# A change to a kernel

A Trainium2 kernel in Tile. Each change is traced through the code before it is run; then its result is given, and at the end why.

## The inputs

From the reference program:

~~~python
D_MODEL = 2048
BATCH = 1
SEQ = 256
DEPTH = 2
MOBA_WIDTH = D_MODEL // 2
MOBA_HEAD_DIM = 64
MOBA_HEADS = MOBA_WIDTH // MOBA_HEAD_DIM
MOBA_BLOCK = 256
MOBA_TOPK = 3
MOBA_Q_CHUNK = 16
ROPE_THETA = 500000.0
ROPE_DIM = MOBA_HEAD_DIM // 4
GMLP_WIDTH = D_MODEL - MOBA_WIDTH
GMLP_CHUNK = 128
GMLP_GROUP_DIM = 128
GMLP_GROUPS = GMLP_WIDTH // GMLP_GROUP_DIM
GMLP_LN_EPS = 1e-5
EVEN_IN_WIDTH = 3 * MOBA_WIDTH + 2 * GMLP_WIDTH
RWKV_HEAD_DIM = 64
RWKV_HEADS = D_MODEL // RWKV_HEAD_DIM
DECAY_LORA = 96
AAA_LORA = 96
MV_LORA = 64
GATE_LORA = 256
RWKV_GN_EPS = 64e-5
D_FF = ((8 * D_MODEL // 3 + 255) // 256) * 256
CONV_WIDTH = 3
NORM_EPS = 1e-6
N_EVEN = (DEPTH + 1) // 2
N_ODD = DEPTH // 2
N_VRES = max(N_ODD - 1, 0)
kernel_name = 'hybrid_moba_gmlp_rwkv7_convffn'
_first_inputs = setup_inputs
_narrow_inputs = setup_inputs
~~~

The reference program's inputs, by name, type and shape:

~~~text
x: float32 [1, 256, 2048]
mix_norm_g: float32 [2, 2048]
ffn_norm_g: float32 [2, 2048]
final_norm_g: float32 [2048]
even_w_in: float32 [1, 2048, 5120]
even_w_out: float32 [1, 2048, 2048]
sgu_ln_g: float32 [1, 1024]
sgu_ln_b: float32 [1, 1024]
sgu_w: float32 [1, 8, 128, 128]
sgu_b: float32 [1, 8, 128]
rwkv_mu: float32 [1, 6, 2048]
rwkv_w_rkv: float32 [1, 3, 2048, 2048]
rwkv_w_o: float32 [1, 2048, 2048]
rwkv_w0: float32 [1, 2048]
rwkv_w1: float32 [1, 2048, 96]
rwkv_w2: float32 [1, 96, 2048]
rwkv_a0: float32 [1, 2048]
rwkv_a1: float32 [1, 2048, 96]
rwkv_a2: float32 [1, 96, 2048]
rwkv_g1: float32 [1, 2048, 256]
rwkv_g2: float32 [1, 256, 2048]
rwkv_k_k: float32 [1, 2048]
rwkv_k_a: float32 [1, 2048]
rwkv_r_k: float32 [1, 2048]
rwkv_gn_g: float32 [1, 2048]
rwkv_gn_b: float32 [1, 2048]
rwkv_v0: float32 [0, 2048]
rwkv_v1: float32 [0, 2048, 64]
rwkv_v2: float32 [0, 64, 2048]
ffn_w_up: float32 [2, 2048, 11264]
ffn_conv_w: float32 [2, 3, 5632]
ffn_conv_b: float32 [2, 5632]
ffn_w_down: float32 [2, 5632, 2048]
~~~

## The kernel

This version passes the check below. Parts that the changes do not touch are left out, as marked.

~~~python
import math
from contextlib import ExitStack
import numpy as np
import concourse.bass as bass
import concourse.tile as tile
from concourse import bass_utils, bacc, mybir
from concourse._compat import with_exitstack
F32 = mybir.dt.float32
F32R = mybir.dt.float32r
AF = mybir.ActivationFunctionType
ALU = mybir.AluOpType
AX = mybir.AxisListType
PSUM = bass.MemoryType.PSUM
P = 128
D = 2048
S = 256
KT = D // P
DFF = 5632
FT = DFF // P
NEG = -1.0e30
VEC = {}
def _vec_layout():
    off = 0
    for name, n in (("mix0", 16), ("ffn0", 16), ("mix1", 16), ("ffn1", 16), ("fin", 16),
                    ("mu", 96), ("w0", 16), ("a0", 16), ("kk", 16), ("ka", 16), ("rk", 16),
                    ("gnb", 16), ("cw0", 132), ("cb0", 44), ("cw1", 132), ("cb1", 44)):
        VEC[name] = off
        off += n
    return off
NVEC = _vec_layout()
CST = {"ident": 0, "cos": 128, "sin": 384, "amask": 640, "tril": 1024}
NCST = 1024 + 128
LEVELS = (2, 4, 8, 16)
# ... lines 34 to 40 stand in the diff
    def __init__(self, ctx, tc, a):
        self.ctx, self.tc, self.nc, self.a = ctx, tc, tc.nc, a
        nc = self.nc
        self.const = ctx.enter_context(tc.tile_pool(name="const", bufs=1))
        self.xpool = ctx.enter_context(tc.tile_pool(name="xpool", bufs=1))
        self.wpool = ctx.enter_context(tc.tile_pool(name="wpool", bufs=1))
        self.spool = ctx.enter_context(tc.tile_pool(name="spool", bufs=1))
        self.ps = ctx.enter_context(tc.tile_pool(name="ps", bufs=1, space=PSUM))
        self.turn = 0
        self.x2 = [self.xpool.tile([P, 2, S], F32, name=f"x{k}") for k in range(KT // 2)]
        self.x = [self.x2[k // 2][:, k % 2] for k in range(KT)]
        self.vec = self.const.tile([P, NVEC], F32, name="vec")
        nc.sync.dma_start(self.vec[:, 0:16], a["vec"][:, 0:16])
        self.ident = self.const.tile([P, 128], F32, name="ident")
        self.mean_col = self.const.tile([P, 1], F32, name="mean_col")
        nc.gpsimd.memset(self.mean_col, 1.0 / D)
        warm = self.spool.tile([P, 1], F32, name="warm")
        nc.scalar.activation(warm, self.mean_col, AF.Gelu)
        self.mhalf = self.const.tile([P, 16], F32, name="mhalf")
        nc.gpsimd.memset(self.mhalf, -0.5)
    def bank(self, tag):
        return self.ps.tile([P, 512], F32, name=tag, bufs=BANKS[tag])
    def dense_bank(self):
        self.turn += 1
        return self.bank(TURNS[self.turn % len(TURNS)])
    def v(self, name, i=0, n=1):
        o = VEC[name] + i
        return self.vec[:, o:o + n]
# ... lines 69 to 75 stand in the diff
        for h in halves:
            nc.scalar.copy(hi[h], raw[h])
        for h in halves:
            nc.vector.tensor_sub(lo[h], raw[h], hi[h])
        return hi, lo
    def feed(self, blocks, pieces):
        nc = self.nc
        for src in blocks:
            n = src.shape[-1]
            raw = self.wpool.tile([P, 1024], F32, name="w_raw", bufs=4)
            nc.sync.dma_start(raw[:, :n], src)
            hi = self.wpool.tile([P, 1024], F32R, name="w_hi", bufs=3)
# ... lines 88 to 94 stand in the diff
                yield
    def dense_f(self, xc, o, sub=2, n=None):
        nc = self.nc
        n = n or len(xc)
        for k in range(n):
            if k % 8 == 0:
                kn = min(8, n - k)
                self.fneed += (kn + 3) // 4
            if k % sub == 0:
                self.fneed += 1
                while self.fdone < self.fneed + AHEAD and next(self.feeder, self) is not self:
                    self.fdone += 1
                if k % 8 == 0:
                    hi, lo = self.fed.pop(0)
            j = k % 8 * P
            h, l = hi[:, j:j + P], lo[:, j:j + P]
# ... lines 111 to 117 left out
    def dense_ag(self, src, xc, ps, mw=P, sub=None, n=None):
# ... lines 119 to 122 left out
        load = lambda k0: self.load_w(src[:, k0 * w:min(k0 + step, n) * w], (min(k0 + step, n) - k0) * w)
        nxt = load(0)
        for k0 in range(0, n, step):
            kn = min(step, n - k0)
            hi, lo = nxt
            for k in range(k0, k0 + kn):
                if k == k0 + kn - 1 and k0 + kn < n:
                    nxt = load(k0 + kn)
                for i, o in enumerate(ps):
                    j = (k - k0) * w + i * mw
                    h, l = hi[:, j:j + mw], lo[:, j:j + mw]
                    xh, xl = xc[k][:, 0:S], xc[k][:, S:2 * S]
                    if o.shape[-1] == S:
# ... lines 136 to 146 left out
    def dense_a(self, src, xc, mw=P, ms=1, two=True):
        ps = [self.dense_bank()[:mw, 0:S * (1 + two)] for _ in range(ms)]
        for _ in self.dense_ag(src, xc, ps, mw):
            pass
        return ps
    def fold(self, out, o):
        t = self.spool.tile([P, S], F32, name="half", bufs=2)[:o.shape[0]]
        self.nc.scalar.copy(t, o[:, S:2 * S])
        self.nc.vector.tensor_add(out, o[:, 0:S], t)
    def accumulate(self, m, o):
        for h in range(0, o.shape[-1], S):
            self.nc.vector.tensor_add(self.x[m], o[:, h:h + S], self.x[m])
    def dense_bg(self, src, xc, ps, pre=lambda k: None, one=0):
        nc = self.nc
        n = KT
        def load(k0):
            pre(k0)
            cut = 1 if k0 < one else 2
            return [self.load_w(src[:, k * 512:(k + cut) * 512], 512 * cut) for k in range(k0, k0 + 2, cut)]
# ... lines 166 to 181 left out
    def dense_b(self, src, xc, pre=lambda k: None, one=0):
        ps = [self.dense_bank() for _ in range(2)]
        for _ in self.dense_bg(src, xc, ps, pre, one):
# ... lines 185 to 191 left out
    def norm_square(self, k):
        nc = self.nc
        sq = self.spool.tile([P, S], F32, name="sq", bufs=2)
        nc.scalar.activation(sq, self.x[k], AF.Square)
        if k == KT - 1:
            self.nlast = sq
        elif k == 0:
            self.nacc = self.spool.tile([P, S], F32, name="sqacc")
            nc.gpsimd.tensor_scalar_add(self.nacc, sq, KT * 1e-6)
        else:
            nc.gpsimd.tensor_add(self.nacc, self.nacc, sq)
    def norm_gain(self, k):
        nc = self.nc
        x, g = self.x[k], self.v(self.ng, k)
        if self.ng == "fin":
            if k % 2 == 0:
                self.nxc.append(self.npool.tile([P, 2, S], F32, name=self.ntag))
            nc.scalar.activation(self.nxc[-1][:, k % 2], x, AF.Identity, scale=g)
        elif self.npool is not None:
            t = self.npool.tile([P, 2 * S], F32R, name=self.ntag)
            nc.scalar.activation(t[:, 0:S], x, AF.Identity, scale=g)
            nc.vector.scalar_tensor_tensor(t[:, S:2 * S], x, g, t[:, 0:S].bitcast(F32),
                                           op0=ALU.mult, op1=ALU.subtract)
            self.nxc.append(t)
# ... lines 216 to 218 left out
    def rsqrt_cols(self, out, src, eps):
        t = self.spool.tile([P, 16], F32, name="rs_tmp", bufs=2)
        n = out.shape[-1]
        self.nc.gpsimd.tensor_scalar_add(t[:, :n], src, eps)
        self.nc.gpsimd.tensor_tensor(out, t[:, :n], self.mhalf[:, :n], op=ALU.pow)
    def norm_end(self):
        nc = self.nc
        ps = self.bank("pa")
        for t in range(2):
            ts_ = slice(t * P, (t + 1) * P)
# ... lines 229 to 233 left out
        nc.gpsimd.tensor_tensor(self.rcol, ms, self.mhalf[:, 0:2], op=ALU.pow)
        self.rb = self.spool.tile([P, S], F32, name="rb", bufs=1)
        pb = self.bank("pa")
        for t in range(2):
            nc.tensor.matmul(pb[:, t * P:(t + 1) * P], self.rcol[:, t:t + 1].to_broadcast([P, P]),
                             self.ident, start=True, stop=True)
        nc.scalar.copy(self.rb, pb[:, 0:S])
        self.pb = pb[:, 0:S]
        return self.nxc
    def split(self, t, src):
        nc = self.nc
        hi, lo = t[:, 0:S], t[:, S:2 * S]
        if len(src.shape) == 3:
            hi, lo = (z.rearrange("p (c t) -> p c t", c=2) for z in (hi, lo))
        nc.scalar.copy(hi, src)
        nc.vector.tensor_sub(lo, src, hi)
    def residual(self, w, xc, ms=1):
        for m in range(0, KT, ms):
            for i, o in enumerate(self.dense_a(w[m // ms], xc, ms=ms, two=len(xc) >= KT and m < KT - 1)):
# ... lines 253 to 258 left out
    def even(self, xcp, ypool, ytag):
        nc, a = self.nc, self.a
        yc = [ypool.tile([P, 2 * S], F32R, name=ytag) for _ in range(KT)]
        with self.tc.tile_pool(name="even", bufs=1) as ev:
# ... lines 263 to 265 left out
            for k in range(KT):
                self.norm_square(k)
            nc.sync.dma_start(self.ident, a["cst"][:, 0:128])
            lnb = ev.tile([P, 3, 1024], F32, name="lnb")
            c2 = ev.tile([P, NCST - 128], F32, name="cst2")
            wsT = ev.tile([P, 8, P], F32, name="wsT")
            cc = lambda n, w: c2[:, CST[n] - 128:CST[n] - 128 + w]
# ... lines 273 to 289 left out
            for b in range(2):
                ps = ps0 if b == 0 else self.dense_b(a["w_evb"][b], xc, consts)
                for t in range(2):
                    gv = ev.tile([P, 4, P], F32, name="gv", bufs=2)
                    nc.scalar.activation(gv.rearrange("p a b -> p (a b)"), ps[t], AF.Gelu,
                                         scale=self.rcol[:, t:t + 1])
                    st = ev.tile([P, 4, 6], F32, name="st", bufs=2)
                    mv = ev.tile([P, 4, 2], F32, name="mv", bufs=2)
                    rs = ev.tile([P, 4], F32, name="rs", bufs=2)
# ... lines 299 to 326 left out
            vt = ev.tile([P, 2, 1024], F32, name="vt")
            for b in range(2):
                ps = self.dense_b(a["w_evb"][2 + b], xc)
                for t in range(2):
                    nc.scalar.activation(vt[:, t, b * 512:(b + 1) * 512], ps[t], AF.Copy,
                                         scale=self.rcol[:, t:t + 1])
# ... lines 333 to 343 left out
    def heads_in(self, p, ev, w):
        nc = self.nc
        q = ev.tile([P, 2, S], F32, name="qk", bufs=3)
        for i in range(2):
# ... lines 348 to 350 left out
                    nc.vector.tensor_add(q[:, 0], q[:, 0], w["qs"][0])
                yield
            raw = ev.tile([P, S], F32, name="qraw", bufs=2)
# ... lines 354 to 356 left out
            for j in range(4):
                src, dst = (slice(32 * b, 32 * b + 32) for b in (j, j ^ 1))
# ... lines 359 to 362 left out
    def heads_scores(self, p, ev, w):
        nc, cc = self.nc, w["cc"]
        q, k = (w[p][:, i] for i in range(2))
        nc.vector.tensor_add(k, k, w["qs"][1])
        yield
        hs = [slice(0, 64), slice(64, 128)]
# ... lines 369 to 392 left out
    def heads_values(self, p, ev, w, yc):
        nc, vt = self.nc, w["vt"]
        hs = [slice(0, 64), slice(64, 128)]
        cols = ((0, slice(0, 128)), (1, slice(128, 384)))
        pTs = []
        for e, mx in zip(*w.pop(p)):
            rc = ev.tile([P, 2], F32, name="src", bufs=2)
# ... lines 400 to 402 left out
            pt = self.bank("pa")
            for i in range(3):
                nc.tensor.transpose(pt[:, i * P:(i + 1) * P], e[:, i * P:(i + 1) * P], self.ident)
            pT = ev.tile([P, 384], F32, name="pT", bufs=2)
            nc.scalar.copy(pT, pt[:, 0:384])
            pTs.append(pT)
            yield
        po = self.bank("pa")
        for h in range(2):
            vs = slice(p * P + 64 * h, p * P + 64 * h + 64)
            nc.tensor.matmul(po[hs[h], 0:256], vt[:, 0, vs], pTs[h][:, 0:256], start=True, stop=False)
            nc.tensor.matmul(po[hs[h], 128:256], vt[:, 1, vs], pTs[h][:, 256:384], start=False, stop=True)
        yield
        self.split(yc[p], po[:, 0:S])
    def ffn(self, l):
        nc, a = self.nc, self.a
        xc, hc = self.nxc, []
        with self.tc.tile_pool(name=f"ffn{l}", bufs=1) as fp:
            for j in range(FT):
# ... lines 422 to 429 left out
                nc.vector.tensor_scalar(cv, gt[:, 0:S], self.v(f"cw{l}", j), self.v(f"cb{l}", j),
                                        op0=ALU.mult, op1=ALU.add)
                for i in (1, 2):
                    nc.vector.scalar_tensor_tensor(cv, gt[:, i:i + S], self.v(f"cw{l}", i * FT + j), cv,
                                                   op0=ALU.mult, op1=ALU.add)
                ou, = self.dense_a(a[f"w_up{l}"][2 * j + 1], xc)
                sg = fp.tile([P, S], F32, name="sg", bufs=2)
                nc.scalar.activation(sg, cv, AF.Silu)
# ... lines 438 to 440 left out
                nc.gpsimd.tensor_mul(up, up, sg)
                t = fp.tile([P, 2 * S], F32R, name="hc", bufs=FT)
                self.split(t, up)
                hc.append(t)
# ... lines 445 to 447 left out
    def final(self, out):
        nc = self.nc
        for k, t in enumerate(self.nxc):
            for h in ((0, 1), (1, 2)) if k == 0 else ((0, 2),):
                e, rb = (nc.gpsimd, self.rb) if k % 3 == 2 else (nc.vector, self.pb)
                v = t[:, h[0]:h[1]]
                e.tensor_mul(v, v, rb.unsqueeze(1).to_broadcast([P, h[1] - h[0], S]))
                nc.sync.dma_start(out[k, :, h[0]:h[1]], v)
    def rwkv(self, xcp):
        nc, a, tc = self.nc, self.a, self.tc
        with ExitStack() as es:
            rp = es.enter_context(tc.tile_pool(name="rw", bufs=1))
# ... lines 460 to 462 left out
            self.cc = lambda n, w, o=0: cr[:, CSR[n] + o:CSR[n] + o + w]
            hv = rp.tile([P, 4, 16], F32, name="hv")
            nc.vector.tensor_scalar_mul(hv[:, 0], self.v("w0", 0, 16), 0.5)
            nc.vector.tensor_scalar_mul(hv[:, 1], self.v("a0", 0, 16), 0.5)
            nc.vector.tensor_scalar_mul(hv[:, 2], self.v("ka", 0, 16), 0.5)
            nc.vector.tensor_scalar(hv[:, 3], hv[:, 2], -1.0, 1.0, op0=ALU.mult, op1=ALU.add)
            self.hv = hv
            vt = rp.tile([P, 2, D], F32, name="vt")
            tl = [rp.tile([P, 2 * S], F32R, name=f"tl{i}") for i in range(2)]
            sg = [rp.tile([P, 2 * S], F32R, name=f"sg{i}") for i in range(2)]
            with tc.tile_pool(name="rwh", bufs=1) as hp:
                hd, xv = [], []
                om = hp.tile([P, 16], F32, name="om")
                nc.vector.tensor_scalar(om, self.v("mu", 48, 16), -1.0, 1.0, op0=ALU.mult, op1=ALU.add)
                def spread(t, m):
                    nc.scalar.copy(t[:, 0:S], m)
                    nc.vector.tensor_sub(t[:, S:2 * S], m, t[:, 0:S])
                for k in range(KT):
                    t = hp.tile([P, 2 * S + 1], F32, name=f"hd{k}")
                    nc.gpsimd.memset(t[:, 0:1], 0.0)
                    hd.append(t)
                def first():
                    for k in range(KT):
                        h, prev = hd[k][:, 1:S + 1], hd[k][:, 0:S]
                        nc.vector.scalar_tensor_tensor(h, self.x[k], self.v("mix1", k), self.pb,
                                                       op0=ALU.mult, op1=ALU.mult)
                        m = hp.tile([P, S], F32, name="mix", bufs=3)
                        nc.scalar.activation(m, h, AF.Identity, scale=om[:, k:k + 1])
                        nc.vector.scalar_tensor_tensor(m, prev, self.v("mu", 48 + k), m,
                                                       op0=ALU.mult, op1=ALU.add)
                        t = xcp.tile([P, 2 * S], F32R, name="xc")
                        spread(t, m)
                        xv.append(t)
                        yield
                def mix(i, k, pool, tag, bufs):
# ... lines 498 to 501 left out
                    nc.vector.scalar_tensor_tensor(m, d[:, S + 1:2 * S + 1], self.v("mu", 16 * i + k),
                                                   d[:, 1:S + 1], op0=ALU.mult, op1=ALU.add)
                    return m
                def mixes(i, out, pool, tag):
                    for k in range(KT):
                        t = pool.tile([P, 2 * S], F32R, name=tag)
                        spread(t, mix(i, k, hp, "mix", 3))
                        out.append(t)
                        yield
                def value(b):
                    ps = [self.dense_bank() for _ in range(2)]
                    yield from self.dense_bg(a["w_v1"][b], xv, ps)
                    for t in range(2):
                        nc.scalar.copy(vt[:, t, b * 512:(b + 1) * 512], ps[t])
                    yield
                def lora(i, src, mw, ms, post):
                    w, ms_, xc = mw * ms, range(ms), []
                    step = 1024 // w // 4 * 4
                    for k in range(LA):
                        xc.append(mix(i, k, hp, "mv", LA))
                        yield
                    ps = [self.bank("sc")[:mw, 0:S] for _ in ms_]
                    for k in range(KT):
                        if k % step == 0:
                            n = min(step, KT - k) * w
                            raw = self.wpool.tile([P, 1024], F32, name="w_raw", bufs=4)
                            nc.sync.dma_start(raw[:, :n], src[:, k * w:k * w + n])
                        for j in ms_:
                            c = k % step * w + j * mw
                            nc.tensor.matmul(ps[j], raw[:, c:c + mw], xc[k], start=k == 0, stop=k == KT - 1)
                        if k % 4 == 3:
                            for q in range(k + LA - 3, min(k + LA + 1, KT)):
                                xc.append(mix(i, q, hp, "mv", LA))
# ... lines 535 to 543 left out
                def post_g(ps):
                    for i, o in enumerate(ps):
                        m = hp.tile([P, S], F32, name="mix", bufs=3)
                        nc.scalar.activation(m, o, AF.Tanh, scale=0.5)
                        nc.vector.tensor_scalar(m, m, 0.5, 0.5, op0=ALU.mult, op1=ALU.add)
                        self.split(sg[i], m)
# ... lines 550 to 555 left out
                lead(f, 4)
                v0 = value(0)
                for k in range(8):
                    lead(f, 2)
                    lead(v0, 1)
                    if k >= 4:
                        lead(lw, 1)
                weave((v0, 1), (value(1), 9), (lw, 17 - 4), (take(mk, 8), 8))
                weave((value(2), 9), (la, 17), (mk, 8))
                v3 = value(3)
                lead(v3, 1)
                weave((v3, 8), (lg, 17), (mr, MR))
            w = dict(xk=xk, xr=xr, vt=vt, tl=tl, sg=sg)
            with tc.tile_pool(name="rws", bufs=1) as sp:
                yc = []
                def part(p0, p1):
                    for p in range(p0, p1):
                        t = mp.tile([P, 2 * S], F32R, name="mx")
                        self.split(t, vt[:, :, p * P:(p + 1) * P])
                        yc.append(t)
                def early(m0, m1):
                    for m in range(m0, m1):
                        o = self.bank("pd")
                        yield from self.dense_f(yc, o)
                        self.accumulate(m, o)
                blocks = [a[n][m][:, j:min(j + 1024, w_)] for n, m_, w_ in (("w_kr", 32, D), ("w_o1", KT, KO * P))
# ... lines 582 to 597 stand in the diff
    def mm3(self, o, wh, wl, t, start, stop):
        xh, xl = t[:, 0:S], t[:, S:2 * S]
        k = wh.shape[0]
        self.nc.tensor.matmul(o, wh, xh[:k], start=start, stop=False)
        self.nc.tensor.matmul(o, wh, xl[:k], start=False, stop=False)
        self.nc.tensor.matmul(o, wl, xh[:k], start=False, stop=stop)
    def pair_in(self, p, sp, w):
        nc, a, cc, hv = self.nc, self.a, self.cc, self.hv
        mm, tt, act = nc.tensor.matmul, nc.vector.tensor_tensor, nc.scalar.activation
        c4 = lambda t: t.rearrange("p (c t) -> p c t", c=4)
        wh, wl = self.load_w(a["w_l2"][p, :, 0:2 * P], 2 * P)
        pz = self.bank("pa")
        for i in range(2):
            self.mm3(pz[:, i * S:(i + 1) * S], wh[:96, i * P:(i + 1) * P], wl[:96, i * P:(i + 1) * P],
                     w["tl"][i], True, True)
        pk = self.bank("pd")
        dk = self.dense_f(w["xk"], pk)
        next(dk)
        yield
        th = sp.tile([P, 4, 65], F32, name="th")
        nc.gpsimd.memset(th[:, :, 0:1], 0.0)
        act(th[:, :, 1:65], c4(pz[:, 0:S]), AF.Tanh, scale=0.5, bias=hv[:, 0, p:p + 1])
        ta = sp.tile([P, S], F32, name="ta", bufs=2)
        act(ta, pz[:, S:2 * S], AF.Tanh, scale=0.5, bias=hv[:, 1, p:p + 1])
        nc.vector.tensor_scalar_add(th[:, :, 1:65], th[:, :, 1:65], 1.0)
        cs = sp.tile([P, 4, 65], F32, name="cs")
        flat = lambda t: t.rearrange("p c t -> p (c t)")
        nc.vector.tensor_tensor_scan(flat(cs), cc("rst", 260), flat(th), 0.0, op0=ALU.mult, op1=ALU.add)
        tt(th, cs, cs[:, :, 32:33].to_broadcast([P, 4, 65]), op=ALU.subtract)
        yield
        E = sp.tile([P, 4, 65], F32, name="E", bufs=2)
# ... lines 629 to 635 stand in the diff
        nc.vector.tensor_scalar(ta, ta, 0.5, 0.5, op0=ALU.mult, op1=ALU.add)
        yield
        yield from dk
        kk = sp.tile([P, S], F32, name="kkt", bufs=2)
        sq = sp.tile([P, S], F32, name="ksq")
        kr = sp.tile([P, S], F32, name="kr", bufs=2)
        self.fold(kr, pk)
        act(kk, kr, AF.Copy, scale=self.v("kk", p))
        act(sq, kr, AF.Square, scale=self.v("kk", p))
        nc.gpsimd.tensor_mul(kp, kr, kp)
        pr = self.bank("pd")
# ... lines 647 to 659 stand in the diff
        rr = sp.tile([P, S], F32, name="kr", bufs=2)
        self.fold(rr, pr)
        tt(ar[:, :, 0::3], ge(c4(rr)), ge(E)[:, :, :, 1:65], op=ALU.mult)
        rk = sp.tile([P, S], F32, name="rkt")
# ... lines 664 to 859 stand in the diff
def take(g, n):
    for _ in range(n):
        if next(g, g) is g:
            return
        yield
def lead(g, n):
    for _ in take(g, n):
        pass
def weave(*gens):
    live = [[g, n, 0] for g, n in gens]
    while live:
        e = min(live, key=lambda t: (t[2] + 0.5) / t[1])
        e[2] += 1
        if next(e[0], live) is live:
            live.remove(e)
@with_exitstack
def tile_trunk(ctx: ExitStack, tc: tile.TileContext, a: dict, out):
    t = Trunk(ctx, tc, a)
    nc = t.nc
    with tc.tile_pool(name="xc", bufs=16) as xcp:
        t.xcp = xcp
        with tc.tile_pool(name="ye", bufs=16) as yp:
            yc = t.even(xcp, yp, "ye")
            t.norm_begin("ffn0", xcp, "xc")
            t.residual(a["w_out0"], yc)
# ... lines 885 to 888 left out
def _pack_a(w):
    k, m = w.shape
    return np.ascontiguousarray(
        w.reshape(k // P, P, m // P, P).transpose(2, 1, 0, 3).reshape(m // P, P, k))
def _pack_b(w):
    k, m = w.shape
# ... lines 895 to 898 left out
def _consts():
    c = np.zeros((P, NCST), np.float32)
    i = np.arange(P)
    c[:, 0:128] = np.eye(P, dtype=np.float32)
# ... lines 903 to 920 left out
def _consts_odd():
# ... lines 922 to 926 left out
    o = CSR["m1"]
    c[:, o:o + 32] = np.where((r % 2 == 0) & (j == r + 1), -1.0, 0.0)
    o = CSR["eye"]
    c[:, o:o + 32] = r == j
    for li, b in enumerate(LEVELS):
        j = np.array([j for j in range(32) if (j // b) % 2 == 0])[None, :]
        o = CSR["lev"] + 16 * li
        c[:, o:o + 16] = np.where((r // (2 * b) == j // (2 * b)) & ((r // b) % 2 == 1), -1.0, 0.0)
    for i in range(2):
        c[:, CSR["par"] + i] = (np.arange(P) // 32) % 2 == i
        c[:, CSR["sel"] + i] = np.arange(P) // 64 == i
    c[:, CSR["rst"]:] = np.arange(4 * 65) % 65 != 0
    return c
def layout(x, mix_norm_g, ffn_norm_g, final_norm_g, even_w_in, even_w_out, sgu_ln_g, sgu_ln_b, sgu_w,
# ... lines 941 to 945 left out
    a["xT"] = np.ascontiguousarray(n(x)[0].T.reshape(KT // 2, 2, P, S).transpose(0, 2, 1, 3))
# ... lines 947 to 953 left out
    a["vec"] = np.ascontiguousarray(np.concatenate(cols, axis=1))
# ... lines 955 to 959 left out
    qp, kp = _pack_a(q[:, perm]), _pack_a(k[:, perm])
    a["w_eva"] = np.concatenate([_pack_a(u), np.stack([qp, kp], 1).reshape(16, P, D)])
# ... lines 962 to 977 left out
    a["w_o1"] = _pack_a(wo[:KO * P])
    a["w_o1b"] = np.ascontiguousarray(
        wo[KO * P:].reshape(KT - KO, P, 8, 256).transpose(2, 1, 0, 3).reshape(8, P, -1))
    nar = lambda t: np.ascontiguousarray(
        n(t)[0].reshape(KT, P, -1).transpose(1, 0, 2).reshape(P, -1))
# ... lines 983 to 988 left out
    a["w_l2"] = l2.reshape(16, P, 512)
    a["gn_g"] = n(rwkv_gn_g)
    return a
_RESULT = "out_0_dram"
def kernel(**inputs):
    arrays = layout(**inputs)
    nc = bacc.Bacc("TRN2", target_bir_lowering=False, num_devices=1)
    aps = {k: nc.dram_tensor(k, v.shape, F32, kind="ExternalInput").ap() for k, v in arrays.items()}
    out = nc.dram_tensor(_RESULT, (KT // 2, P, 2, S), F32, kind="ExternalOutput").ap()
# ... lines 998 to 1002 left out
~~~

## The check

Each version is built for the chip and then run in the instruction-level simulator with its race detector on. The run must end, and the outputs must be finite and agree with the reference within bounds. A version can fail by a data race, a semaphore race, a deadlock, NaN or inf, wrong values, a read of memory that it has not written, or a refusal by the build. The simulator fills memory that was never written with NaN and refuses most reads of bytes that still belong to an earlier tile. Tile gives a tile its slot at its first write; tiles of one tag take their slots in the order in which the code first writes them, while other ready work may be reordered; a deadlock over slots is found when the kernel is built. The race detector takes semaphore waits and drains, with what follows from them, as order. Queue order serves between TensorE's matmuls and transposes, except in the row-tile case below; on another engine it does not order a compute instruction's write after an earlier compute instruction's read, whatever the distance. It also counts as data races, when nothing orders them, two engines on one PSUM bank and 32-partition quadrant, reads included; two matmuls from different row tiles of one tiling mode into one bank and quadrant; and two Pool instructions in which different Q7 cores both read or both write the same 16 partitions, the cores being counted from each operand's start partition. A wait on an engine's compute instruction covers its earlier compute instructions. Most reads of SBUF or PSUM bytes last written under another tensor's name are refused, padding included.

## Change 1, to the kernel above

~~~diff
--- before.py
+++ after.py
@@ -34,7 +34,7 @@
 CSR = {"aq": 0, "m1": 256, "eye": 288, "lev": 320, "par": 384, "sel": 386, "rst": 388}
 NCSR = 388 + 4 * 65
 DEC = math.exp(-0.5) / 2
-KO = 12
+KO = 14
 BANKS = {"pd": 2, "pa": 2, "sc": 2, "po": 1, "pi": 1}
 TURNS = ("pd", "pd", "po", "pi")
 class Trunk:
@@ -69,7 +69,12 @@
     def load_w(self, src, n, np_=P):
         nc = self.nc
         raw = self.wpool.tile([P, 1024], F32, name="w_raw", bufs=4)
-        nc.sync.dma_start(raw[:np_, :n], src)
+        if isinstance(src, list):
+            n *= len(src)
+            for i, s in enumerate(src):
+                nc.sync.dma_start(raw[:np_, i * s.shape[-1]:(i + 1) * s.shape[-1]], s)
+        else:
+            nc.sync.dma_start(raw[:np_, :n], src)
         hi = self.wpool.tile([P, 1024], F32R, name="w_hi", bufs=3)
         lo = self.wpool.tile([P, 1024], F32R, name="w_lo", bufs=3)
         halves = [(slice(None, np_), slice(j, min(j + 512, n))) for j in range(0, n, 512)]
@@ -88,7 +93,8 @@
             lo = self.wpool.tile([P, 1024], F32R, name="w_lo", bufs=3)
             self.fed.append((hi, lo))
             for j in range(0, n, 512):
-                nc.scalar.copy(hi[:, j:j + 512], raw[:, j:j + 512])
+                e = min(j + 512, n)
+                nc.scalar.copy(hi[:, j:e], raw[:, j:e])
                 yield
             for j in range(0, n, pieces):
                 nc.vector.tensor_sub(lo[:, j:j + pieces], raw[:, j:j + pieces], hi[:, j:j + pieces])
@@ -582,16 +588,18 @@
                           for m in range(m_) for j in range(0, w_, 1024)]
                 self.fed, self.fneed, self.fdone = [], 0, 0
                 self.feeder = self.feed(blocks, 2 * P)
-                for i in range(18):
-                    out = self.pair_out(i - 2, sp, w) if i >= 2 else iter(())
-                    solve = self.pair_solve(i - 1, sp, w) if 0 <= i - 1 < 16 else iter(())
-                    inp = self.pair_in(i, sp, w) if i < 16 else iter(())
-                    if i == 16:
-                        part(0, KO)
-                        inp = early(0, ME)
-                    if i == 17:
-                        inp = early(ME, KT)
-                    weave((out, 17), (solve, NA), (inp, NE[i - 16] if i >= 16 else NB))
+                def inputs(j):
+                    yield from self.pair_in(2 * j, sp, w)
+                    for i, _ in enumerate(self.pair_in(2 * j + 1, sp, w)):
+                        if j == 7 and i >= 12 and len(yc) < KO - 2:
+                            part(len(yc), min(len(yc) + 2, KO - 2))
+                        yield
+                for j in range(9):
+                    chain = self.quad(j - 1, sp, w) if j else iter(())
+                    lead(chain, 2)
+                    if j == 8:
+                        part(len(yc), KO)
+                    weave((chain, NC), (inputs(j), 2 * NB) if j < 8 else (early(0, KT), KT * 7))
             part(KO, KT)
             self.norm_begin("ffn1", xcp, "xc")
             self.residual(a["w_o1b"], yc[KO:], 2)
@@ -629,7 +637,7 @@
         Ei = sp.tile([P, 4, 65], F32, name="Ei", bufs=2)
         act(flat(E), flat(th), AF.Exp, scale=-DEC)
         act(flat(Ei), flat(th), AF.Exp, scale=DEC)
-        fs = sp.tile([P, 3], F32, name="fs", bufs=3)
+        fs = sp.tile([P, 3], F32, name="fs", bufs=4)
         tt(fs, E[:, 0:3, 64], Ei[:, 1:4, 0], op=ALU.mult)
         kp = sp.tile([P, S], F32, name="kp", bufs=2)
         nc.vector.tensor_scalar(kp, ta, hv[:, 2, p:p + 1], hv[:, 3, p:p + 1], op0=ALU.mult, op1=ALU.add)
@@ -647,13 +655,6 @@
         dr = self.dense_f(w["xr"], pr)
         next(dr)
         yield
-        pn = self.bank("pa")
-        for c in range(2):
-            nc.tensor.transpose(pn[:, c * P:(c + 1) * P], sq[:, c * P:(c + 1) * P], self.ident)
-        n4 = sp.tile([P, 2, 4], F32, name="n4", bufs=2)
-        nc.vector.tensor_reduce(n4[:, 0], c4(pn[:, 0:S]), axis=AX.X, op=ALU.add)
-        nc.gpsimd.tensor_scalar_max(n4[:, 0], n4[:, 0], 1e-24)
-        nc.gpsimd.tensor_tensor(n4[:, 1], n4[:, 0], self.mhalf[:, 0:4], op=ALU.pow)
         yield from dr
         ar = sp.tile([P, 2, 4, 64], F32, name="ar", bufs=3)
         ge = lambda t: t.rearrange("p (g e) t -> p g e t", e=2)
@@ -664,196 +665,214 @@
         nc.vector.scalar_tensor_tensor(rk, rr, self.v("rk", p), kp, op0=ALU.mult, op1=ALU.mult)
         yield
         pb = self.bank("pa")
-        for c in range(2):
-            nc.tensor.transpose(pb[:, c * P:(c + 1) * P], rk[:, c * P:(c + 1) * P], self.ident)
-        bo = sp.tile([P, 4], F32, name="bo", bufs=3)
-        nc.vector.tensor_reduce(bo, c4(pb[:, 0:S]), axis=AX.X, op=ALU.add)
-        w[p] = dict(E=E, Ei=Ei, fs=fs, kk=kk, kp=kp, ta=ta, n4=n4, ar=ar, bo=bo)
-    def pair_solve(self, p, sp, w):
-        nc, cc = self.nc, self.cc
+        for i, t in enumerate((sq, rk)):
+            for c in range(2):
+                nc.tensor.transpose(pb[:, i * S + c * P:i * S + (c + 1) * P], t[:, c * P:(c + 1) * P], self.ident)
+        n8 = sp.tile([P, 2, 4], F32, name="n8", bufs=4)
+        nc.vector.tensor_reduce(n8.rearrange("p i n -> p (i n)"), pb.rearrange("p (n t) -> p n t", t=64),
+                                axis=AX.X, op=ALU.add)
+        n4 = sp.tile([P, 4], F32, name="n4", bufs=4)
+        nc.gpsimd.tensor_scalar_max(n4, n8[:, 0], 1e-24)
+        nc.gpsimd.tensor_tensor(n4, n4, self.mhalf[:, 0:4], op=ALU.pow)
+        w[p] = dict(E=E, Ei=Ei, fs=fs, kk=kk, kp=kp, ta=ta, n4=n4, ar=ar, bo=n8[:, 1])
+        yield
+    def quad(self, j, sp, w):
+        nc, a, cc, vt = self.nc, self.a, self.cc, w["vt"]
         mm, tt = nc.tensor.matmul, nc.vector.tensor_tensor
+        Q = range(2)
         hs = [slice(0, 64), slice(64, 128)]
+        qs = [slice(32 * q, 32 * q + 32) for q in range(4)]
         c2 = lambda t: t.rearrange("p (c t) -> p c t", c=2)
         c4 = lambda t: t.rearrange("p (c t) -> p c t", c=4)
-        d = w[p]
-        Ei, E, kk, ar = d["Ei"], d["E"], d["kk"], d["ar"]
-        bk = sp.tile([P, 2, 256], F32, name="bk")
-        kp = d["kp"].rearrange("p (c e t) -> p c e t", c=2, e=2)
-        Ei2 = Ei.rearrange("p (c e) t -> p c e t", e=2)
-        be = sp.tile([P, S], F32, name="be")
-        nc.gpsimd.tensor_mul(c4(be), c4(d["ta"]), Ei[:, :, 1:65])
-        for e in range(2):
-            nc.gpsimd.tensor_mul(bk[:, :, 192 * e:192 * e + 64], kp[:, :, e], Ei2[:, :, e, 1:65])
-        nx = sp.tile([P, 4, 64], F32, name="nx")
-        nc.gpsimd.tensor_copy(nx, d["n4"][:, 1].unsqueeze(2).to_broadcast([P, 4, 64]))
-        pn = self.bank("pa")
-        for c in range(2):
-            nc.tensor.transpose(pn[:, c * P:(c + 1) * P],
-                                nx[:, 2 * c:2 * c + 2].rearrange("p h n -> p (h n)"), self.ident)
-        tt(kk, kk, pn[:, 0:S], op=ALU.mult)
-        yield
         ge = lambda t: t.rearrange("p (g e) t -> p g e t", e=2)
-        tt(ar[:, :, 1:3], ge(c4(kk)), ge(E)[:, :, :, 0:64], op=ALU.mult)
-        tt(bk[:, :, 64:192], c2(be), c2(kk), op=ALU.mult)
-        yield
-        AQ = sp.tile([P, 4, 2, P], F32, name="AQ", bufs=2)
-        bk4 = bk.rearrange("p c (e n) -> p (c e) n", e=2)
-        ar4 = ar.rearrange("p g (e a) t -> p (g e) (a t)", e=2)
-        pqs = [self.bank("pa") for _ in range(2)]
-        for c in range(4):
+        flat = lambda t: t.rearrange("p a t -> p (a t)")
+        ds = [w.pop(2 * j + z) for z in Q]
+        ar4 = [d["ar"].rearrange("p g (e a) t -> p (g e) (a t)", e=2) for d in ds]
+        bk = sp.tile([P, 2, 2, 256], F32, name="bk", tag="bkuv")
+        be = sp.tile([P, 2, S], F32, name="be", tag="bebv")
+        nx = sp.tile([P, 2, 4, 64], F32, name="nx", tag="nxon")
+        pn = self.bank("sc")
+        for z, d in enumerate(ds):
+            nc.scalar.copy(nx[:, z], d["n4"].unsqueeze(2).to_broadcast([P, 4, 64]))
+            for c in range(2):
+                nc.tensor.transpose(pn[:, z * S + c * P:z * S + (c + 1) * P],
+                                    nx[:, z, 2 * c:2 * c + 2].rearrange("p h n -> p (h n)"), self.ident)
+            kp = d["kp"].rearrange("p (c e t) -> p c e t", c=2, e=2)
+            Ei2 = d["Ei"].rearrange("p (c e) t -> p c e t", e=2)
+            nc.gpsimd.tensor_mul(c4(be[:, z]), c4(d["ta"]), d["Ei"][:, :, 1:65])
+            for e in range(2):
+                nc.gpsimd.tensor_mul(bk[:, z, :, 192 * e:192 * e + 64], kp[:, :, e], Ei2[:, :, e, 1:65])
+        yield
+        for z, d in enumerate(ds):
+            tt(d["kk"], d["kk"], pn[:, z * S:(z + 1) * S], op=ALU.mult)
+            tt(d["ar"][:, :, 1:3], ge(c4(d["kk"])), ge(d["E"])[:, :, :, 0:64], op=ALU.mult)
+            tt(bk[:, z, :, 64:192], c2(be[:, z]), c2(d["kk"]), op=ALU.mult)
+        yield
+        AQ = sp.tile([P, 8, 2, P], F32, name="AQ")
+        bk4 = [bk[:, z].rearrange("p c (e n) -> p (c e) n", e=2) for z in Q]
+        for z in Q:
+            pqs = [self.bank(n) for n in (("sc", "sc"), ("po", "pi"))[z]]
+            for c in range(4):
+                for h in range(2):
+                    mm(pqs[h][:, c * P:(c + 1) * P], bk4[z][hs[h], c], ar4[z][hs[h], c], start=True, stop=True)
             for h in range(2):
-                mm(pqs[h][:, c * P:(c + 1) * P], bk4[hs[h], c], ar4[hs[h], c],
-                   start=True, stop=True)
-            if c == 1:
-                yield
-        for h in range(2):
-            tt(AQ[:, 2 * h:2 * h + 2].rearrange("p i e t -> p i (e t)"), c2(pqs[h]),
-               cc("aq", 2 * P).unsqueeze(1).to_broadcast([P, 2, 2 * P]), op=ALU.mult)
-        pt = self.bank("pa")
-        for c in range(3):
-            nc.tensor.transpose(pt[:, c * P:(c + 1) * P], bk4[:, c], self.ident)
-        tm = sp.tile([P, 3, P], F32, name="tm", bufs=2)
-        nc.scalar.copy(tm.rearrange("p a t -> p (a t)"), pt[:, 0:384])
-        yield
-        X = sp.tile([P, 4, 32], F32, name="X")
-        Z = sp.tile([P, 4, 32], F32, name="Z")
-        qs = [slice(32 * q, 32 * q + 32) for q in range(4)]
-        flat = lambda t: t.rearrange("p a t -> p (a t)")
+                i = 4 * z + 2 * h
+                tt(AQ[:, i:i + 2].rearrange("p i e t -> p i (e t)"), c2(pqs[h]),
+                   cc("aq", 2 * P).unsqueeze(1).to_broadcast([P, 2, 2 * P]), op=ALU.mult)
+            yield
+        X = sp.tile([P, 8, 32], F32, name="X")
+        Z = sp.tile([P, 8, 32], F32, name="Z")
         AT = lambda q, t: AQ[qs[q], :, 1 - q // 2, 32 * (t + q // 2 * 2):32 * (t + q // 2 * 2) + 32]
         for q in range(4):
             (nc.vector if q % 2 else nc.gpsimd).tensor_mul(
-                Z[qs[q]], AT(q, q % 2), cc("m1", 32)[qs[q]].unsqueeze(1).to_broadcast([32, 4, 32]))
-        tt(Z, Z, cc("eye", 32).unsqueeze(1).to_broadcast([P, 4, 32]), op=ALU.add)
+                Z[qs[q]], AT(q, q % 2), cc("m1", 32)[qs[q]].unsqueeze(1).to_broadcast([32, 8, 32]))
+        tm = sp.tile([P, 2, 3, P], F32, name="tm")
+        pts = [self.bank("sc") for _ in Q]
+        for z in Q:
+            for c in range(3):
+                nc.tensor.transpose(pts[z][:, c * P:(c + 1) * P], bk4[z][:, c], self.ident)
+            nc.scalar.copy(flat(tm[:, z]), pts[z][:, 0:384])
+        tt(Z, Z, cc("eye", 32).unsqueeze(1).to_broadcast([P, 8, 32]), op=ALU.add)
         nc.vector.transpose(flat(X), flat(Z))
         yield
         for li, b in enumerate(LEVELS):
             fh = lambda t: t.rearrange("p (n two b) -> p n two b", two=2, b=b)[:, :, 0, :]
             py = self.bank("pi")
-            for i in range(4):
+            for i in range(8):
                 for q in range(4):
                     mm(py[qs[q], i * 16:(i + 1) * 16], AT(q, q % 2)[:, i], fh(X[qs[q], i]), start=True, stop=True)
-            Y = sp.tile([P, 4, 16], F32, name="Y", bufs=2)
-            tt(Y, py[:, 0:64].rearrange("p (i n) -> p i n", i=4),
-               cc("lev", 16, 16 * li).unsqueeze(1).to_broadcast([P, 4, 16]), op=ALU.mult)
+            Y = sp.tile([P, 8, 16], F32, name="Y", bufs=2)
+            tt(Y, py[:, 0:128].rearrange("p (i n) -> p i n", i=8),
+               cc("lev", 16, 16 * li).unsqueeze(1).to_broadcast([P, 8, 16]), op=ALU.mult)
             yield
-            pu = self.bank("pi")
-            for i in range(4):
+            pu = self.bank("po")
+            for i in range(8):
                 for q in range(4):
                     mm(pu[qs[q], i * 16:(i + 1) * 16], Z[qs[q], i], Y[qs[q], i], start=True, stop=True)
             xf = X.rearrange("p i (n two b) -> p (i n) two b", two=2, b=b)[:, :, 0, :]
-            tt(xf, pu[:, 0:64].rearrange("p (m b) -> p m b", b=b), xf, op=ALU.add)
+            tt(xf, pu[:, 0:128].rearrange("p (m b) -> p m b", b=b), xf, op=ALU.add)
             nc.vector.transpose(flat(Z), flat(X))
             yield
-        Z6 = sp.tile([P, 4, 2, 32], F32, name="Z6", bufs=2)
-        for j in range(2):
-            nc.gpsimd.tensor_mul(Z6[:, :, j], Z, cc("par", 1, j).unsqueeze(2).to_broadcast([P, 4, 32]))
+        Z6 = sp.tile([P, 8, 2, 32], F32, name="Z6")
+        for i in range(2):
+            nc.gpsimd.tensor_mul(Z6[:, :, i], Z, cc("par", 1, i).unsqueeze(2).to_broadcast([P, 8, 32]))
         py = self.bank("pi")
-        for i in range(4):
+        for i in range(8):
             for q in (0, 2):
                 mm(py[qs[q + 1], i * 32:(i + 1) * 32], AT(q, 1)[:, i], X[qs[q], i], start=True, stop=True)
-        Y3 = sp.tile([P, 4, 32], F32, name="Y3")
-        nc.vector.tensor_scalar_mul(flat(Y3)[qs[1]], py[qs[1], 0:P], -1.0)
-        nc.scalar.mul(flat(Y3)[qs[3]], py[qs[3], 0:P], -1.0)
-        yield
-        pu = self.bank("pi")
-        for i in range(4):
+        Y3 = sp.tile([P, 8, 32], F32, name="Y3", tag="Yg")
+        nc.vector.tensor_scalar_mul(flat(Y3)[qs[1]], py[qs[1], 0:S], -1.0)
+        nc.scalar.mul(flat(Y3)[qs[3]], py[qs[3], 0:S], -1.0)
+        yield
+        pu = self.bank("po")
+        for i in range(8):
             for q in (0, 2):
                 mm(pu[qs[q], i * 32:(i + 1) * 32], Y3[qs[q + 1], i], Z[qs[q + 1], i], start=True, stop=True)
-        nc.vector.tensor_copy(Z6[qs[0], :, 1], pu[qs[0], 0:P].rearrange("p (i n) -> p i n", i=4))
-        nc.scalar.copy(Z6[qs[2], :, 1], pu[qs[2], 0:P].rearrange("p (i n) -> p i n", i=4))
-        yield
-        d.update(AQ=AQ, tm=tm, Z=Z6.rearrange("p i two n -> p i (two n)"))
-    def pair_out(self, p, sp, w):
-        nc, a, cc = self.nc, self.a, self.cc
-        mm, tt = nc.tensor.matmul, nc.vector.tensor_tensor
-        hs = [slice(0, 64), slice(64, 128)]
-        c2 = lambda t: t.rearrange("p (c t) -> p c t", c=2)
-        d, vt = w[p], w["vt"]
-        ar, AQ, tm, Z, fs, bo = (d[n] for n in ("ar", "AQ", "tm", "Z", "fs", "bo"))
-        gng = sp.tile([P, P], F32, name="gng", bufs=2)
-        nc.sync.dma_start(gng, a["gn_g"][:, p * P:(p + 1) * P].to_broadcast([P, P]))
-        pc = slice(p * P, (p + 1) * P)
-        UV = sp.tile([P, 4, P], F32, name="UV")
+        nc.vector.tensor_copy(Z6[qs[0], :, 1], pu[qs[0], 0:S].rearrange("p (i n) -> p i n", i=8))
+        nc.scalar.copy(Z6[qs[2], :, 1], pu[qs[2], 0:S].rearrange("p (i n) -> p i n", i=8))
+        Z = Z6.rearrange("p i two n -> p i (two n)")
+        vq = vt[:, :, 2 * j * P:2 * (j + 1) * P]
+        UV = sp.tile([P, 2, 4, P], F32, name="UV", tag="bkuv")
         for e in range(2):
-            nc.gpsimd.tensor_copy(UV[hs[e], e::2], vt[hs[e], :, pc])
-        on = sp.tile([P, 4, 64], F32, name="on")
-        bv = sp.tile([P, 4, 64], F32, name="bv")
-        nc.gpsimd.tensor_mul(bv.rearrange("p (c h) n -> p c h n", c=2),
-                             vt[:, :, pc].rearrange("p c (h n) -> p c h n", h=2),
-                             bo.rearrange("p (c h) -> p c h", c=2).unsqueeze(3).to_broadcast([P, 2, 2, 64]))
-        on2 = on.rearrange("p (c h) n -> p c (h n)", c=2)
-        ar4 = ar.rearrange("p g (e a) t -> p (g e) (a t)", e=2)
-        po = self.bank("po")
+            nc.gpsimd.tensor_copy(UV[hs[e], :, e::2], vq[hs[e]].rearrange("p c (z n) -> p z c n", z=2))
+        gng = sp.tile([P, 2, P], F32, name="gng", tag="Yg")
+        nc.sync.dma_start(gng.rearrange("p z n -> p (z n)"),
+                          a["gn_g"][:, 2 * j * P:2 * (j + 1) * P].to_broadcast([P, S]))
+        on = sp.tile([P, 2, 4, 64], F32, name="on", tag="nxon")
+        bv = sp.tile([P, 2, 4, 64], F32, name="bv", tag="bebv")
+        for z, d in enumerate(ds):
+            nc.gpsimd.tensor_mul(bv[:, z].rearrange("p (c h) n -> p c h n", c=2),
+                                 vq[:, :, z * P:(z + 1) * P].rearrange("p c (h n) -> p c h n", h=2),
+                                 d["bo"].rearrange("p (c h) -> p c h", c=2).unsqueeze(3).to_broadcast([P, 2, 2, 64]))
+        on2 = on.rearrange("p z (c h) n -> p z c (h n)", c=2)
+        yield
+        po = [self.bank("po"), self.bank("pi")]
         st = sr = None
         for c in range(4):
             g, e = c // 2, c % 2
             hv, hu = hs[e], hs[1 - e]
-            uh = lambda h: UV[:, c, 64 * h:64 * h + 64]
-            pc_ = po[:, c * P:(c + 1) * P]
+            uh = lambda z, h: UV[:, z, c, 64 * h:64 * h + 64]
+            pc = [t[:, c * P:(c + 1) * P] for t in po]
             if c:
-                mm(pc_, ar4[:, c], st, start=True, stop=False)
-            for h in range(2):
-                mm(pc_[hu, h * 64:h * 64 + 64], AQ[hv, 2 * h + g, e, 64 * (1 - e):64 * (2 - e)], uh(h)[hv],
-                   start=c == 0, stop=c == 0 or h == 1)
-            R = sp.tile([P, P], F32, name="R")
-            nc.scalar.copy(R[hu], pc_[hu])
+                for z in Q:
+                    mm(pc[z], ar4[z][:, c], st[z], start=True, stop=False)
+            R = sp.tile([P, 2, P], F32, name="R", tag="Rg")
+            for z in Q:
+                for h in range(2):
+                    mm(pc[z][hu, h * 64:h * 64 + 64], AQ[hv, 4 * z + 2 * h + g, e, 64 * (1 - e):64 * (2 - e)],
+                       uh(z, h)[hv], start=c == 0, stop=c == 0 or h == 1)
+                nc.scalar.copy(R[hu, z], pc[z][hu])
             yield
-            pU = self.bank("sc")
-            for h in range(2):
-                mm(pU[hu, h * 64:h * 64 + 64], Z[hu, 2 * h + g], R[hu, h * 64:h * 64 + 64], start=True, stop=True)
-            nc.vector.tensor_scalar_mul(UV[hu, c], pU[hu, 0:P], -1.0)
+            pU = self.bank("sc").rearrange("p (z n) -> p z n", z=2)
+            for z in Q:
+                for h in range(2):
+                    mm(pU[hu, z, h * 64:h * 64 + 64], Z[hu, 4 * z + 2 * h + g], R[hu, z, h * 64:h * 64 + 64],
+                       start=True, stop=True)
+            nc.vector.tensor_scalar_mul(UV[hu, :, c], pU[hu, :, 0:P], -1.0)
             yield
             if c < 3:
+                for z in Q:
+                    for h in range(2):
+                        mm(pU[hs[h], z, P:P + 64], tm[:, z, c, hs[h]], uh(z, h), start=True, stop=True)
+                sn = sp.tile([P, 2, 64], F32, name="sr", bufs=2)
+                st = []
+                for z, d in enumerate(ds):
+                    if c:
+                        nc.vector.scalar_tensor_tensor(sn[:, z], sr[:, z], d["fs"][:, c - 1:c], pU[:, z, P:P + 64],
+                                                       op0=ALU.mult, op1=ALU.add)
+                    else:
+                        nc.vector.tensor_copy(sn[:, z], pU[:, z, P:P + 64])
+                    st3 = sp.tile([P, 2, 64], F32, name="st", bufs=2)
+                    nc.vector.scalar_tensor_tensor(st3, sn[:, z].unsqueeze(1).to_broadcast([P, 2, 64]),
+                                                   d["fs"][:, c:c + 1],
+                                                   cc("sel", 2).unsqueeze(2).to_broadcast([P, 2, 64]),
+                                                   op0=ALU.mult, op1=ALU.mult)
+                    st.append(st3.rearrange("p h n -> p (h n)"))
+                sr = sn
+            for z in Q:
                 for h in range(2):
-                    mm(pU[hs[h], P:P + 64], tm[:, c, hs[h]], uh(h), start=True, stop=True)
-                sn = sp.tile([P, 64], F32, name="sr", bufs=2)
-                if c:
-                    nc.vector.scalar_tensor_tensor(sn, sr, fs[:, c - 1:c], pU[:, P:P + 64],
-                                                   op0=ALU.mult, op1=ALU.add)
-                else:
-                    nc.vector.tensor_copy(sn, pU[:, P:P + 64])
-                sr = sn
-                st3 = sp.tile([P, 2, 64], F32, name="st", bufs=2)
-                nc.vector.scalar_tensor_tensor(st3, sr.unsqueeze(1).to_broadcast([P, 2, 64]), fs[:, c:c + 1],
-                                               cc("sel", 2).unsqueeze(2).to_broadcast([P, 2, 64]),
-                                               op0=ALU.mult, op1=ALU.mult)
-                st = st3.rearrange("p h n -> p (h n)")
-            for h in range(2):
-                mm(pc_[hv, h * 64:h * 64 + 64], AQ[:, 2 * h + g, e, 64 * e:64 * e + 64], uh(h),
-                   start=c == 0, stop=c == 0 or h == 1)
-            nc.scalar.copy(on2[hv, g], pc_[hv])
+                    mm(pc[z][hv, h * 64:h * 64 + 64], AQ[:, 4 * z + 2 * h + g, e, 64 * e:64 * e + 64], uh(z, h),
+                       start=c == 0, stop=c == 0 or h == 1)
+                nc.scalar.copy(on2[hv, z, g], pc[z][hv])
             yield
-        s6 = sp.tile([P, 4, 6], F32, name="s6", bufs=2)
-        mv = sp.tile([P, 4, 2], F32, name="mv4", bufs=2)
-        rs = sp.tile([P, 4], F32, name="rs4", bufs=2)
-        for i in range(4):
-            nc.vector.bn_stats(s6[:, i], on[:, i])
+        on8 = on.rearrange("p z i n -> p (z i) n")
+        s6 = sp.tile([P, 8, 6], F32, name="s6")
+        mv = sp.tile([P, 8, 2], F32, name="mv4")
+        rs = sp.tile([P, 8], F32, name="rs4")
+        for i in range(8):
+            nc.vector.bn_stats(s6[:, i], on8[:, i])
             nc.vector.bn_aggr(mv[:, i], s6[:, i])
+            if i == 3:
+                yield
         self.rsqrt_cols(rs, mv[:, :, 1], 64e-5)
         yield
-        mb = sp.tile([P, 4], F32, name="mb", bufs=2)
+        mb = sp.tile([P, 8], F32, name="mb")
         nc.gpsimd.tensor_scalar_mul(mb, mv[:, :, 0], -1.0)
         nc.gpsimd.tensor_mul(mb, mb, rs)
-        for i in range(4):
-            nc.scalar.activation(on[:, i], on[:, i], AF.Identity, scale=rs[:, i:i + 1], bias=mb[:, i:i + 1])
-        nc.gpsimd.tensor_mul(on2, on2, gng.unsqueeze(1).to_broadcast([P, 2, P]))
-        yield
-        nc.gpsimd.tensor_add(on, on, bv)
-        yield
-        wh, wl = self.load_w(a["w_l2"][p, :, 2 * P:4 * P], 2 * P)
-        pg = self.bank("sc")
-        for i in range(2):
-            self.mm3(pg[:, 0:S], wh[:, i * P:(i + 1) * P], wl[:, i * P:(i + 1) * P], w["sg"][i], i == 0, i == 1)
-        g = sp.tile([P, S], F32, name="g")
-        nc.scalar.copy(g, pg[:, 0:S])
-        for c in range(2):
-            nc.tensor.transpose(pg[:, S + c * P:S + (c + 1) * P], on2[:, c], self.ident)
-        nc.vector.scalar_tensor_tensor(vt[:, :, pc], c2(pg[:, S:2 * S]), self.v("gnb", p), c2(g),
-                                       op0=ALU.add, op1=ALU.mult)
-        del w[p]
-        yield
-NA, NB = 13.5, 20.5
-ME, NE = 8, (30, 40)
+        for i in range(8):
+            nc.scalar.activation(on8[:, i], on8[:, i], AF.Identity, scale=rs[:, i:i + 1], bias=mb[:, i:i + 1])
+            if i == 3:
+                yield
+        yield
+        for z in Q:
+            nc.gpsimd.tensor_mul(on2[:, z], on2[:, z], gng[:, z].unsqueeze(1).to_broadcast([P, 2, P]))
+            nc.gpsimd.tensor_add(on[:, z], on[:, z], bv[:, z])
+        yield
+        wh2, wl2 = self.load_w([a["w_l2"][2 * j + z, :, 2 * P:4 * P] for z in Q], 2 * P)
+        for z in Q:
+            p = 2 * j + z
+            wh, wl = (t[:, 2 * z * P:2 * (z + 1) * P] for t in (wh2, wl2))
+            pg = self.bank("sc")
+            for i in range(2):
+                self.mm3(pg[:, 0:S], wh[:, i * P:(i + 1) * P], wl[:, i * P:(i + 1) * P], w["sg"][i], i == 0, i == 1)
+            g = sp.tile([P, S], F32, name="g", tag="Rg")
+            nc.scalar.copy(g, pg[:, 0:S])
+            for c in range(2):
+                nc.tensor.transpose(pg[:, S + c * P:S + (c + 1) * P], on2[:, z, c], self.ident)
+            nc.vector.scalar_tensor_tensor(vt[:, :, p * P:(p + 1) * P], c2(pg[:, S:2 * S]), self.v("gnb", p), c2(g),
+                                           op0=ALU.add, op1=ALU.mult)
+            yield
+NB, NC = 20.5, 34
 AHEAD = 5
 RL = 5
 LA, MR = 8, 14
~~~

### Trace

1. The hunks, in order.
- `KO` 12→14: `w_o1` rows become 1792 wide, `w_o1b` covers 2 k-tiles, `yc` is split at 14.
- `load_w`: a list source, one DMA per entry into `w_raw`, `n *= len(src)`.
- `feed`: the copy end is clamped to `n`.
- Main loop: 9 trips of `quad(j-1)` woven with `inputs(j)`, and `part` (tag `mx`) is called earlier.
- `fs` bufs 3→4. The `sq` transpose moves to the end of `pair_in`; new `n8`, `n4` (bufs 4) on bank `pa`.
- `pair_solve` and `pair_out` merge into `quad`: shared tags `bkuv`, `bebv`, `nxon`, `Yg`, `Rg` with one slot each, banks `sc`, `po`, `pi`, and i ranges 4→8.
- `NB, NC = 20.5, 34`.

2. `feed` with KO=14. The blocks are 1024 and 768 wide. For n=768 the copies are 0:512 and 512:768, which is 2 yields = (6+3)//4, and the subtractions at 0, 256, 512 are 3 yields, matching `k % sub == 0` at k=8, 10, 12. The clamp keeps the copy off raw[768:1024]. The residual receives `w_o1b` rows of 2·256=512, and `two` is False as before; the `step` lines 119 to 122 are left out.

3. `load_w` list: two sources of 256 columns, written at raw[0:256] and raw[256:512], n=512, one half. `wh2[:, 2zP:2(z+1)P]` matches those offsets.

4. `part`. Does it read `vt` columns before `quad` finishes them? In j=7 it covers p 0..11, finished by quad(5) during j=6. At j=8 it covers 12 and 13, finished by quad(6) during j=7; `lead(chain, 2)` of quad(7) writes no `vt`. The slot count of `mx` is in left-out lines, as are the `xk` tiles drawn from it.

5. Slot lifetimes across two pairs. `E`, `Ei`, `ta`, `kp` and `kkt` have bufs=2, so pair 2j takes the slot of pair 2j-2. The last readers in `quad` are:
- stage 0: `c4(d["ta"])`, `d["Ei"]`, `kp`;
- stage 1: `d["kk"]`, `d["E"]`.
Both stages are traced by `lead(chain, 2)` before `inputs(j)` starts, so each release precedes the new first write. `fs`, `n8` and `n4` have 4 slots and at most 4 live tiles: two in `quad`, two in `inputs`.

6. `ar` keeps `bufs=3`, while four can be wanted. Tiles 2j-2 and 2j-1 stay live until `mm(pc[z], ar4[z][:, c], ...)` at c=3. Pair 2j takes the third slot, and pair 2j+1 needs the slot of 2j-2. Is its first write traced before that matmul?
- `quad` yields: 1, 2, then 3-4 (AQ), 5, 6-13 (levels), 14, 15, then three per c, so c=3 begins after yield 24. With two led, that is chain step 23, key (22+0.5)/34=0.662.
- `pair_in` yields: 1 after `next(dk)`, 2, 3, then `yield from dk`. `dense_f` lines 111 to 117 are left out; `KT * 7` for 14 k-tiles suggests one yield per 2 k, so 8 per call and 7 remaining. That gives 4-10, 11 after `next(dr)`, 12-18, the `ar` write then yield 19, and yield 20, near NB=20.5.
- The second pair's `ar` write is step 39 of 41, key 38.5/41=0.939.
The releasing matmul is traced well before, so the wait is only backward in trace order.

7. Shared one-slot tags, in first-write order.
- `bkuv`: `bk` is last read by the `tm` transposes (stage 4), and `UV` is written at stage 14. The next `bk` follows the c=3 matmuls.
- `bebv`: `be` is read at stage 1, then `bv`.
- `nxon`: `nx` is read at stage 0, then `on`.
- `Yg`: `Y3` [8,32] is read by the `pu` matmuls, then `gng` [2,128], both 1024 B.
- `Rg`: four `R`, then two `g`, each read before the next write.
`UV`: the Pool copies write `hs[e]` at c=e, e+2, which is `hv`; `UV[hu, :, c]` is written by VectorE before `uh(z, h)` is read in full. Every read byte is written under the new name. `st` has 2 slots for z=0,1, both read at the top of the next c before reallocation.

8. Bank rotation. Stage 0 `pn` takes `sc` and is released after stage 1. The z=0 `pqs` take two `sc`, so one waits for that release, which is earlier in trace. z=1 takes `po` and `pi`, freed by the previous quad's last `nc.scalar.copy(on2...)`. `pts` wait on the AQ multiplies. `early` uses only `pd`, `pair_in` only `pa` and `pd`. No cycle appears.

9. Row tiles within a bank.
- `pqs[h]`: row tile h has its own bank.
- Levels: row q writes quadrant q only, columns up to 128.
- `py` and `pu` of the 64 stage: rows 0 and 64 go to different quadrants, up to column 256.
- `pc[z]`: one bank per z. The sequence full K, then `AQ[hv]` K=64 into `hu`, then K=128 into `hv` is unchanged per bank. At c+1 the K=64 row is the other half but writes the other quadrants.
- `pU`: both z use row `hu` and quadrants `hu`; the `tm` matmuls are K=128, with VectorE's read in between. Columns are z·256+0..128 and z·256+128..192, disjoint.

10. Written-bits. Every `pU` matmul has `start=True, stop=True`, so clearing bits harms nothing. In `pc[z]` for c>0, the start matmul covers 128 partitions and the four later ones accumulate with no other start in that bank. This needs `po` and `pi` to be separate banks, which the 512 columns that each z writes force anyway.

11. Two engines on a bank. `py[qs[1]]` goes to VectorE and `py[qs[3]]` to ScalarE, different quadrants. `pb` is read only by `tensor_reduce`, as [128, 8, 64] over all 512 written columns. `sq` has one slot and is read at the end of `pair_in`, before the next pair's write.

12. Operands. `nc.scalar.copy(nx[:, z], broadcast)` reads fp32 SBUF with step 0; the Trainium skill does not say this is refused. `UV[hu, :, c]` against `pU[hu, :, 0:P]` is [64,2,128] on both sides. The Pool copy starts both operands at `hs[e]` with [64,2,2,128]. Pool touches no PSUM. In `tensor_scalar_max(n4, n8[:, 0])` then the in-place `pow`, each core keeps its own partitions. `rsqrt_cols` uses n=8 ≤ 16.

13. Values. `n8[:, 0]` holds the `sq` sums and `n8[:, 1]` the `rk` sums, in (c h) order as before. The AQ index `4z+2h+g` agrees with the write `i = 4z+2h` and with `Z`.

14. Space in `rws`, per partition.
- Old: bk 2048, UV 2048, be, bv, nx, on 4096, AQ 8192, tm 3072, X, Z 1024, Y 512, Z6 2048, Y3 512, gng 1024, R 512, g 1024, sr 512 = 26624.
- New: 4096+2048+2048+8192+3072+2048+1024+2048+1024+1024+1024 = 27648.
Growth is about 1 KiB plus small statistics tiles. The whole total cannot be formed from the printed lines.

15. Weighing. No fault follows from the printed lines. The riskiest new access is the fourth `ar` on three slots, closed by the trace order 0.662 < 0.939, together with `lead(chain, 2)` for the two-slot tiles. Open points are the unseen `mx` slot count and the space margin. The version is expected to pass.

Verdict before the run: it passes the check (chance of passing: 66 in 100).

### Result

The version passed the check. It also gave the right result on a Trainium2 chip.

## Why change 1 passed

A near version read memory that it had not written, or went out of bounds:

~~~text
RuntimeError: Attempt to read data for sbuf tensor w_raw_19326 (id: 2851) accessed memory that's potentially conflicting with
  - w_raw_19066 (line 90, id: 2804)
~~~

From that version to this one:

~~~diff
--- before.py
+++ after.py
@@ -94,5 +94,6 @@
             self.fed.append((hi, lo))
             for j in range(0, n, 512):
-                nc.scalar.copy(hi[:, j:j + 512], raw[:, j:j + 512])
+                e = min(j + 512, n)
+                nc.scalar.copy(hi[:, j:e], raw[:, j:e])
                 yield
             for j in range(0, n, pieces):
~~~

The tightest place is the weight feeder. `KO = 14` makes each `w_o1` row 14·128 = 1792 wide, and `blocks` cuts it into 1024 and 768 columns. For the short block, `nc.sync.dma_start(raw[:, :n], src)` writes only columns 0:768 of a 1024-column `w_raw` slot.

The near version's `nc.scalar.copy(hi[:, j:j + 512], raw[:, j:j + 512])` reads 512:1024 at j=512, so 256 columns still belong to an earlier tile in that slot. The message names that pair: `w_raw_19326` is read while conflicting with `w_raw_19066`. The deciding rule comes from the check and its message: most reads of bytes that still belong to an earlier tile are refused, this copy's among them.

The same copy stood in the kernel with `KO = 12`, where the rows were 1536 = 1024 + 512 and 512 divided every block. Now `e = min(j + 512, n)` ends the second copy at 768. The subtraction loop needs no clamp, because `pieces` is 256 and 768 = 3·256.

In the printed lines `dense_f` reads this block only up to `j = k % 8 * P` = 640, ending at column 768. The stray columns would therefore likely go unused on a chip (not run).

The trace in hindsight. Step 2 decided it: "The clamp keeps the copy off raw[768:1024]". One detail is false: step 9 gives rows 0 and 64 for both `py` and `pu` of the 64 stage, but that `pu` reads its operands at `qs[q + 1]`, rows 32 and 96. Its outputs still go to different quadrants, `qs[0]` and `qs[2]`, so the step's conclusion stands. Step 15 ranked the three `ar` slots as the riskiest access, whereas the near run failed at the feeder's copy, which it left unclamped.

Step 6 took the yield count of `dense_f` from a guess at left-out lines, so 0.939 is unconfirmed; 0.662 recounts from printed code. Step 4 rested on the unseen `mx` slot count. Step 12 closed the broadcast `nc.scalar.copy(nx[:, z], ...)` on the skill's silence.

The build, the check and the chip run settle the `mx` slots, the `ar` slots, the space margin and that operand.

To carry over. When a constant changes the width of a block loaded into part of a shared slot, recompute the last block's width and test every fixed-size copy step against it. A step that does not divide the width needs its end clamped to the loaded columns, or the columns past them written first in the same tile.
